# A change to a kernel

A Trainium2 kernel in Tile. Each change is traced through the code before it is run; then its result is given, and at the end why.

## The inputs

From the reference program:

~~~python
D_MODEL = 2048
BATCH = 1
SEQ = 512
DEPTH = 1
N_MIXERS = 2
GRID_W = 64
NA_HEADS = 16
NA_HEAD_DIM = D_MODEL // NA_HEADS
WIN_H = 8
WIN_W = 16
ML_PROJ_FACTOR = 2
ML_INNER = ML_PROJ_FACTOR * D_MODEL
ML_HEADS = 4
ML_HEAD_DIM = ML_INNER // ML_HEADS
ML_QKV_BLOCK = 4
ML_CONV_K = 4
ML_CHUNK = 64
MLP_HIDDEN = 4 * D_MODEL
RMS_EPS = 1e-6
LN_EPS = 1e-5
kernel_name = 'hybrid_natten_mlstm_encoder'
_drawn_inputs = setup_inputs
def setup_inputs(seed: int = 0) -> dict:
    key = jax.random.key(seed)
    ks = iter(jax.random.split(key, 32))
    nrm = lambda shape, s: jax.random.normal(next(ks), shape, jnp.float32) * s
    n_a = (DEPTH + N_MIXERS - 1) // N_MIXERS
    n_m = DEPTH // N_MIXERS
    D, I, NH = D_MODEL, ML_INNER, ML_HEADS
    f_bias = jnp.tile(jnp.linspace(3.0, 6.0, NH, dtype=jnp.float32), 2)
    return {
        'x': nrm((BATCH, SEQ, D), 1.0),
        'norm_mix': 1.0 + nrm((DEPTH, D), 0.02),
        'norm_mlp': 1.0 + nrm((DEPTH, D), 0.02),
        'na_w_qkv': nrm((n_a, D, 3 * D), D ** -0.5),
        'na_q_gain': 1.0 + nrm((n_a, NA_HEAD_DIM), 0.02),
        'na_k_gain': 1.0 + nrm((n_a, NA_HEAD_DIM), 0.02),
        'na_rel_bias': nrm((n_a, NA_HEADS, 2 * WIN_H - 1, 2 * WIN_W - 1), 0.1),
        'na_w_o': nrm((n_a, D, D), D ** -0.5),
        'ml_w_up': nrm((n_m, D, 2 * I), D ** -0.5),
        'ml_conv_w': nrm((n_m, ML_CONV_K, I), ML_CONV_K ** -0.5),
        'ml_conv_b': nrm((n_m, I), 0.02),
        'ml_w_q': nrm((n_m, I // ML_QKV_BLOCK, ML_QKV_BLOCK, ML_QKV_BLOCK), ML_QKV_BLOCK ** -0.5),
        'ml_w_k': nrm((n_m, I // ML_QKV_BLOCK, ML_QKV_BLOCK, ML_QKV_BLOCK), ML_QKV_BLOCK ** -0.5),
        'ml_w_v': nrm((n_m, I // ML_QKV_BLOCK, ML_QKV_BLOCK, ML_QKV_BLOCK), ML_QKV_BLOCK ** -0.5),
        'ml_w_ig': nrm((n_m, 3 * I, 2 * NH), (3 * I) ** -0.5),
        'ml_b_ig': nrm((n_m, 2 * NH), 0.1),
        'ml_w_fg': nrm((n_m, 3 * I, 2 * NH), (3 * I) ** -0.5),
        'ml_b_fg': f_bias[None, :] + nrm((n_m, 2 * NH), 0.1),
        'ml_out_norm': 1.0 + nrm((n_m, I), 0.02),
        'ml_skip': 1.0 + nrm((n_m, I), 0.02),
        'ml_w_down': nrm((n_m, I, D), I ** -0.5),
        'mlp_w1': nrm((DEPTH, D, MLP_HIDDEN), D ** -0.5),
        'mlp_w2': nrm((DEPTH, MLP_HIDDEN, D), MLP_HIDDEN ** -0.5),
    }
def setup_inputs(seed=0):
    import zlib
    import numpy as np
    out = dict(_drawn_inputs(seed))
    spreads = {}
    factors = {'norm_mix': 8.0,
     'norm_mlp': 8.889,
     'na_q_gain': 8.0,
     'na_k_gain': 8.0,
     'na_rel_bias': 3.809}
    for name, (base, spread) in spreads.items():
        noise = np.random.default_rng([zlib.crc32(name.encode()), seed]).standard_normal(out[name].shape)
        drawn = base * np.exp(spread * noise) if base else spread * noise
        out[name] = __import__('jax').numpy.asarray(drawn.astype(out[name].dtype))
    for name, factor in factors.items():
        out[name] = (out[name] * factor).astype(out[name].dtype)
    return out
~~~

## The kernel

This version passes the check below.

~~~python
from contextlib import ExitStack
import numpy as np
import concourse.bass as bass
import concourse.tile as tile
from concourse import mybir
from concourse.masks import make_identity
from concourse._compat import with_exitstack
F32 = mybir.dt.float32
F32R = mybir.dt.float32r
AF = mybir.ActivationFunctionType
ALU = mybir.AluOpType
AX = mybir.AxisListType
P = 128
T = 512
D = 2048
KT = D // P
ROWS, COLS = 8, 64
HEADS = 16
WIN_W = 16
HID = 8192
NCH = HID // D
QB = 4
CPB = COLS // QB
KW = 256
KSTART = (0, 64, 192, 256)
BOFF = (16, 8, 8, 0)
VOFF = (0, 128, 64, 192, 320, 256, 384)
VTILE = ((0, 1), (2, 3), (3, 4), (5, 6))
BW = 48 * ROWS
EPS = 1e-6
SCALE = float(P) ** -0.5
NEG = -3.0e38
def window_masks():
    m = np.full((QB, P, KW), NEG, np.float32)
    for b in range(QB):
        for cl in range(CPB):
            c = b * CPB + cl
            c0 = min(max(c - WIN_W // 2, 0), COLS - WIN_W)
            k0 = c0 - KSTART[b] // ROWS
            m[b, cl * ROWS:(cl + 1) * ROWS, k0 * ROWS:(k0 + WIN_W) * ROWS] = 0.0
    return m
@with_exitstack
def natten_mlp_kernel(ctx, tc, x, norm_mix, norm_mlp, w_qkv, q_gain, k_gain, bias, masks, w_o, w1, w2, out):
    nc = tc.nc
    const = ctx.enter_context(tc.tile_pool(name="const", bufs=1))
    act = ctx.enter_context(tc.tile_pool(name="act", bufs=16))
    res = ctx.enter_context(tc.tile_pool(name="res", bufs=16))
    work = ctx.enter_context(tc.tile_pool(name="work", bufs=32))
    raw = ctx.enter_context(tc.tile_pool(name="raw", bufs=2))
    hl = ctx.enter_context(tc.tile_pool(name="hl", bufs=4))
    small = ctx.enter_context(tc.tile_pool(name="small", bufs=4))
    pmm = ctx.enter_context(tc.tile_pool(name="pmm", bufs=3, space=bass.MemoryType.PSUM))
    pat = ctx.enter_context(tc.tile_pool(name="pat", bufs=5, space=bass.MemoryType.PSUM))
    def wtile(name, dt=F32):
        return work.tile([P, T], dt, tag="w", name=name)
    def bank(name):
        return pat.tile([P, T], F32, tag="b", name=name)
    ident = const.tile([P, P], F32, name="ident")
    make_identity(nc, ident)
    ones = const.tile([P, P], F32, name="ones")
    nc.vector.memset(ones, 1.0 / P)
    ones_r = const.tile([P, P], F32R, name="ones_r")
    nc.vector.tensor_copy(out=ones_r, in_=ones)
    onesd = const.tile([P, P], F32, name="onesd")
    nc.vector.memset(onesd, 1.0 / D)
    onesd_r = const.tile([P, P], F32R, name="onesd_r")
    nc.vector.tensor_copy(out=onesd_r, in_=onesd)
    eps = const.tile([P, 1], F32, name="eps")
    nc.vector.memset(eps, EPS)
    g_mix = const.tile([P, KT], F32, name="g_mix")
    g_mlp = const.tile([P, KT], F32, name="g_mlp")
    g_q = const.tile([P, 1], F32, name="g_q")
    g_k = const.tile([P, 1], F32, name="g_k")
    for dst, src in ((g_mix, norm_mix), (g_mlp, norm_mlp), (g_q, q_gain), (g_k, k_gain)):
        nc.gpsimd.dma_start(out=dst, in_=src.rearrange("(k p) -> p k", p=P))
    x_v = x.rearrange("(r j c) d -> j c r d", r=ROWS, j=QB)
    out_v = out.rearrange("(r j c) d -> j c r d", r=ROWS, j=QB)
    def load_x(n):
        t = raw.tile([P, QB, T], F32, tag="raw", name=f"x_{n}")
        for j in range(QB):
            nc.scalar.dma_start(out=t[:, j, :], in_=x_v[j, :, :, n * T:(n + 1) * T])
        return t
    def transposed(src, cols, name):
        ps = bank(name)
        for j in range(QB):
            nc.tensor.transpose(out=ps[:, j * P:(j + 1) * P], in_=src[:, j, cols], identity=ident)
        return ps
    def split(src, name):
        h = wtile(f"{name}h", F32R)
        l = wtile(f"{name}l", F32R)
        nc.scalar.activation(h, src, AF.Copy)
        nc.vector.tensor_tensor(out=l, in0=src, in1=h.bitcast(F32), op=ALU.subtract)
        return h, l
    def load_w(src, name):
        t = raw.tile([P, KT, P], F32, tag="raw", name=f"w_{name}")
        nc.sync.dma_start(out=t, in_=src.rearrange("(k p) n -> p k n", p=P))
        parts = []
        for i in range(4):
            h = hl.tile([P, 4, P], F32R, tag="wh", name=f"wh_{name}_{i}")
            l = hl.tile([P, 4, P], F32R, tag="wl", name=f"wl_{name}_{i}")
            s = t[:, 4 * i:4 * i + 4, :]
            nc.scalar.activation(h, s, AF.Copy)
            nc.vector.tensor_tensor(out=l, in0=s, in1=h.bitcast(F32), op=ALU.subtract)
            parts.append((h, l))
        return parts
    def product(src, a, name):
        w = load_w(src, name)
        ps = pmm.tile([P, T], F32, tag="mm", name=f"mm_{name}")
        for k in range(KT):
            h, l = w[k // 4]
            ah, al = a[k]
            nc.tensor.matmul(out=ps, lhsT=h[:, k % 4, :], rhs=ah, start=(k == 0), stop=False)
            nc.tensor.matmul(out=ps, lhsT=h[:, k % 4, :], rhs=al, start=False, stop=False)
            nc.tensor.matmul(out=ps, lhsT=l[:, k % 4, :], rhs=ah, start=False, stop=(k == KT - 1))
        return ps
    def rsqrt_mean(sq, ones_t, name, pool_out=None):
        sh, sl = split(sq, f"sq_{name}")
        ms = bank(f"ms_{name}")
        nc.tensor.matmul(out=ms, lhsT=ones_t, rhs=sh, start=True, stop=False)
        nc.tensor.matmul(out=ms, lhsT=ones_t, rhs=sl, start=False, stop=True)
        ln = wtile(f"ln_{name}")
        nc.scalar.activation(ln, ms, AF.Ln, bias=eps)
        y = wtile(f"y_{name}")
        nc.scalar.activation(y, ln, AF.Exp, scale=-0.5)
        u = wtile(f"u_{name}")
        nc.vector.scalar_tensor_tensor(out=u, in0=y, scalar=-0.5, in1=y, op0=ALU.mult, op1=ALU.mult)
        v = wtile(f"v_{name}")
        nc.vector.scalar_tensor_tensor(out=v, in0=ms, scalar=eps, in1=u, op0=ALU.add, op1=ALU.mult)
        r = pool_out if pool_out is not None else wtile(f"r_{name}")
        nc.vector.scalar_tensor_tensor(out=r, in0=v, scalar=1.5, in1=y, op0=ALU.add, op1=ALU.mult)
        return r
    xa = []
    sqa = const.tile([P, T], F32, name="sqa")
    for n in range(4):
        t = load_x(n)
        for m in range(4):
            k = 4 * n + m
            ps = transposed(t, slice(m * P, (m + 1) * P), f"xt_{k}")
            h = act.tile([P, T], F32R, tag="h", name=f"xh_{k}")
            l = act.tile([P, T], F32R, tag="l", name=f"xl_{k}")
            nc.scalar.activation(h, ps, AF.Copy, scale=g_mix[:, k:k + 1])
            nc.vector.scalar_tensor_tensor(out=l, in0=ps, scalar=g_mix[:, k:k + 1], in1=h.bitcast(F32),
                                           op0=ALU.mult, op1=ALU.subtract)
            if k == 0:
                nc.scalar.activation(sqa, ps, AF.Square)
            else:
                sq = wtile(f"xsq_{k}")
                nc.scalar.activation(sq, ps, AF.Square)
                nc.gpsimd.tensor_tensor(out=sqa, in0=sqa, in1=sq, op=ALU.add)
            xa.append((h, l))
    rstd = const.tile([P, T], F32, name="rstd")
    rsqrt_mean(sqa, onesd_r, "x", rstd)
    mask = [wtile(f"mask_{i}") for i in range(2)]
    for i in range(2):
        nc.gpsimd.dma_start(out=mask[i].rearrange("p (b k) -> p b k", b=2),
                            in_=masks[2 * i:2 * i + 2].rearrange("b p k -> p b k"))
    def qk_head(h, off, gain, name):
        ps = product(w_qkv[:, off + h * P:off + (h + 1) * P], xa, f"{name}{h}")
        q = wtile(f"{name}_{h}")
        nc.vector.tensor_tensor(out=q, in0=ps, in1=rstd, op=ALU.mult)
        sq = wtile(f"{name}s_{h}")
        nc.scalar.activation(sq, q, AF.Square)
        r = rsqrt_mean(sq, ones_r, f"{name}{h}")
        qn = wtile(f"{name}n_{h}")
        nc.vector.scalar_tensor_tensor(out=qn, in0=q, scalar=gain, in1=r, op0=ALU.mult, op1=ALU.mult)
        return split(qn, f"{name}n_{h}")
    def v_head(h):
        ps = product(w_qkv[:, 2 * D + h * P:2 * D + (h + 1) * P], xa, f"v{h}")
        vt = wtile(f"vt_{h}")
        nc.vector.tensor_tensor(out=vt, in0=ps, in1=rstd, op=ALU.mult)
        parts = []
        for g in range(2):
            offs = VOFF[4 * g:4 * g + 4]
            n = len(offs) * P
            pv = bank(f"pv_{h}_{g}")
            for i, o in enumerate(offs):
                nc.tensor.transpose(out=pv[:, i * P:(i + 1) * P], in_=vt[:, o:o + P], identity=ident)
            vh = wtile(f"vh_{h}_{g}", F32R)
            vl = wtile(f"vl_{h}_{g}", F32R)
            nc.scalar.activation(vh[:, :n], pv[:, :n], AF.Copy)
            nc.vector.tensor_tensor(out=vl[:, :n], in0=pv[:, :n], in1=vh[:, :n].bitcast(F32), op=ALU.subtract)
            parts.append((vh, vl))
        return parts
    def attend(h, q, k, v):
        bt = wtile(f"bt_{h}")
        nc.gpsimd.dma_start(out=bt[:, :BW], in_=bias[h])
        o = bank(f"o_{h}")
        for pr in range(2):
            bm = wtile(f"bm_{h}_{pr}")
            for i in range(2):
                b = 2 * pr + i
                nc.vector.tensor_tensor(out=bm[:, i * KW:(i + 1) * KW], in0=mask[pr][:, i * KW:(i + 1) * KW],
                                        in1=bt[:, BOFF[b] * ROWS:BOFF[b] * ROWS + KW], op=ALU.add)
            s = bank(f"s_{h}_{pr}")
            for i in range(2):
                b = 2 * pr + i
                qs, ks, os = slice(b * P, (b + 1) * P), slice(KSTART[b], KSTART[b] + KW), slice(i * KW, (i + 1) * KW)
                nc.tensor.matmul(out=s[:, os], lhsT=q[0][:, qs], rhs=k[0][:, ks], start=True, stop=False)
                nc.tensor.matmul(out=s[:, os], lhsT=q[0][:, qs], rhs=k[1][:, ks], start=False, stop=False)
                nc.tensor.matmul(out=s[:, os], lhsT=q[1][:, qs], rhs=k[0][:, ks], start=False, stop=True)
            t = wtile(f"t_{h}_{pr}")
            nc.vector.scalar_tensor_tensor(out=t, in0=s, scalar=SCALE, in1=bm, op0=ALU.mult, op1=ALU.add)
            nm = small.tile([P, 2], F32, tag="nm", name=f"nm_{h}_{pr}")
            nc.vector.tensor_reduce(out=nm, in_=t.rearrange("p (b k) -> p b k", b=2), axis=AX.X, op=ALU.max, negate=True)
            sm = small.tile([P, 2], F32, tag="sm", name=f"sm_{h}_{pr}")
            e = wtile(f"e_{h}_{pr}")
            for i in range(2):
                nc.scalar.activation(e[:, i * KW:(i + 1) * KW], t[:, i * KW:(i + 1) * KW], AF.Exp,
                                     bias=nm[:, i:i + 1], accum_out=sm[:, i:i + 1])
            rs = small.tile([P, 2], F32, tag="rs", name=f"rs_{h}_{pr}")
            nc.vector.reciprocal(out=rs, in_=sm)
            p = wtile(f"p_{h}_{pr}")
            for i in range(2):
                nc.vector.tensor_scalar(out=p[:, i * KW:(i + 1) * KW], in0=e[:, i * KW:(i + 1) * KW],
                                        scalar1=rs[:, i:i + 1], scalar2=None, op0=ALU.mult)
            pt = bank(f"pt_{h}_{pr}")
            for i in range(4):
                nc.tensor.transpose(out=pt[:, i * P:(i + 1) * P], in_=p[:, i * P:(i + 1) * P], identity=ident)
            ph = wtile(f"ph_{h}_{pr}", F32R)
            pl = wtile(f"pl_{h}_{pr}", F32R)
            nc.scalar.activation(ph, pt, AF.Copy)
            nc.vector.tensor_tensor(out=pl, in0=pt, in1=ph.bitcast(F32), op=ALU.subtract)
            for i in range(2):
                b = 2 * pr + i
                qs = slice(b * P, (b + 1) * P)
                for n in range(2):
                    vi = VTILE[b][n]
                    vh, vl = (z[:, (vi % 4) * P:(vi % 4 + 1) * P] for z in v[vi // 4])
                    ks = slice((2 * i + n) * P, (2 * i + n + 1) * P)
                    nc.tensor.matmul(out=o[:, qs], lhsT=vh, rhs=ph[:, ks], start=(n == 0), stop=False)
                    nc.tensor.matmul(out=o[:, qs], lhsT=vh, rhs=pl[:, ks], start=False, stop=False)
                    nc.tensor.matmul(out=o[:, qs], lhsT=vl, rhs=ph[:, ks], start=False, stop=(n == 1))
        r = res.tile([P, T], F32, tag="r", name=f"at_{h}")
        nc.scalar.activation(r, o, AF.Copy)
        return r
    heads = []
    for h in range(HEADS):
        q = qk_head(h, 0, g_q, "q")
        k = qk_head(h, D, g_k, "k")
        v = v_head(h)
        heads.append(attend(h, q, k, v))
    oa = [split(heads[h], f"oa_{h}") for h in range(HEADS)]
    xb = []
    acc = []
    for f in range(KT):
        if f % 4 == 0:
            xr = load_x(f // 4)
        ps = product(w_o[:, f * P:(f + 1) * P], oa, f"o{f}")
        px = transposed(xr, slice((f % 4) * P, (f % 4 + 1) * P), f"xr_{f}")
        xt = small.tile([P, T], F32, tag="xt", name=f"xr_{f}", bufs=1)
        nc.scalar.activation(xt, px, AF.Copy)
        a = res.tile([P, T], F32, tag="r", name=f"acc_{f}")
        nc.vector.tensor_tensor(out=a, in0=ps, in1=xt, op=ALU.add)
        if f == 0:
            nc.scalar.activation(sqa, a, AF.Square)
        else:
            sq = small.tile([P, T], F32, tag="xt", name=f"asq_{f}", bufs=1)
            nc.scalar.activation(sq, a, AF.Square)
            nc.gpsimd.tensor_tensor(out=sqa, in0=sqa, in1=sq, op=ALU.add)
        h = act.tile([P, T], F32R, tag="h", name=f"ah_{f}")
        l = act.tile([P, T], F32R, tag="l", name=f"al_{f}")
        nc.scalar.activation(h, a, AF.Copy, scale=g_mlp[:, f:f + 1])
        nc.vector.scalar_tensor_tensor(out=l, in0=a, scalar=g_mlp[:, f:f + 1], in1=h.bitcast(F32),
                                       op0=ALU.mult, op1=ALU.subtract)
        xb.append((h, l))
        acc.append(a)
    rstd2 = const.tile([P, T], F32, name="rstd2")
    for c in range(NCH):
        ha = []
        for n in range(KT):
            col = (c * KT + n) * P
            ps = product(w1[:, col:col + P], xb, f"h{c}_{n}")
            if c == 0 and n == 0:
                rsqrt_mean(sqa, onesd_r, "a", rstd2)
            z = small.tile([P, T], F32, tag="z", name=f"z_{c}_{n}", bufs=2)
            nc.vector.scalar_tensor_tensor(out=z, in0=ps, scalar=0.0, in1=rstd2, op0=ALU.max, op1=ALU.mult)
            nc.scalar.activation(z, z, AF.Square)
            ha.append(split(z, f"ha_{c}_{n}"))
        for f in range(KT):
            ps = product(w2[c * D:(c + 1) * D, f * P:(f + 1) * P], ha, f"y{c}_{f}")
            nc.vector.tensor_tensor(out=acc[f], in0=acc[f], in1=ps, op=ALU.add)
            if c == NCH - 1:
                py = bank(f"py_{f}")
                for j in range(QB):
                    nc.tensor.transpose(out=py[:, j * P:(j + 1) * P], in_=acc[f][:, j * P:(j + 1) * P], identity=ident)
                y = small.tile([P, QB, P], F32, tag="z", name=f"yo_{f}", bufs=2)
                nc.scalar.activation(y.rearrange("p j d -> p (j d)"), py, AF.Copy)
                for j in range(QB):
                    nc.scalar.dma_start(out=out_v[j, :, :, f * P:(f + 1) * P], in_=y[:, j, :])
def kernel(**inputs):
    import concourse.bacc as bacc
    from concourse.bass_utils import run_bass_kernel_spmd
    a = {k: np.asarray(v) for k, v in inputs.items()}
    rb = a["na_rel_bias"][0]
    wide = np.zeros((HEADS, rb.shape[1], 63), np.float32)
    wide[:, :, 16:47] = rb
    cl = np.arange(CPB)[:, None, None, None]
    r = np.arange(ROWS)[None, :, None, None]
    u = np.arange(48)[None, None, :, None]
    i = np.arange(ROWS)[None, None, None, :]
    bias = wide[:, i - r + 7 + 0 * u + 0 * cl, u - cl + 15 + 0 * r + 0 * i].reshape(HEADS, P, BW)
    ins = {
        "x": a["x"].reshape(T, D),
        "norm_mix": a["norm_mix"].reshape(D),
        "norm_mlp": a["norm_mlp"].reshape(D),
        "w_qkv": a["na_w_qkv"][0],
        "q_gain": a["na_q_gain"].reshape(P),
        "k_gain": a["na_k_gain"].reshape(P),
        "bias": bias,
        "masks": window_masks(),
        "w_o": a["na_w_o"][0],
        "w1": a["mlp_w1"][0],
        "w2": a["mlp_w2"][0],
    }
    nc = bacc.Bacc("TRN2", target_bir_lowering=False, num_devices=1)
    arrays, args = {}, []
    for name, v in ins.items():
        v = np.ascontiguousarray(v)
        arrays[f"in_{name}"] = v
        args.append(nc.dram_tensor(f"in_{name}", v.shape, mybir.dt.from_np(v.dtype), kind="ExternalInput").ap())
    out = nc.dram_tensor("out_0", (T, D), F32, kind="ExternalOutput").ap()
    with tile.TileContext(nc) as tc:
        natten_mlp_kernel(tc, *args, out)
    res = run_bass_kernel_spmd(nc, [arrays], core_ids=[0])
    return res.results[0]["out_0"].reshape(a["x"].shape)
~~~

## The check

Each version is built for the chip and then run in the instruction-level simulator with its race detector on. The run must end, and the outputs must be finite and agree with the reference within bounds. A version can fail by a data race, a semaphore race, a deadlock, NaN or inf, wrong values, a read of memory that it has not written, or a refusal by the build. The simulator fills memory that was never written with NaN and refuses most reads of bytes that still belong to an earlier tile. Tile gives a tile its slot at its first write; tiles of one tag take their slots in the order in which the code first writes them, while other ready work may be reordered; a deadlock over slots is found when the kernel is built.

## Change 1, to the kernel above

~~~diff
--- before.py
+++ after.py
@@ -21,32 +21,33 @@
 NCH = HID // D
 QB = 4
 CPB = COLS // QB
-KW = 256
-KSTART = (0, 64, 192, 256)
-BOFF = (16, 8, 8, 0)
-VOFF = (0, 128, 64, 192, 320, 256, 384)
-VTILE = ((0, 1), (2, 3), (3, 4), (5, 6))
+NPC = 4
+KTP = KT // NPC
 BW = 48 * ROWS
 EPS = 1e-6
 SCALE = float(P) ** -0.5
 NEG = -3.0e38
 def window_masks():
-    m = np.full((QB, P, KW), NEG, np.float32)
-    for b in range(QB):
+    def mask(block, first, width):
+        m = np.full((P, width * ROWS), NEG, np.float32)
         for cl in range(CPB):
-            c = b * CPB + cl
-            c0 = min(max(c - WIN_W // 2, 0), COLS - WIN_W)
-            k0 = c0 - KSTART[b] // ROWS
-            m[b, cl * ROWS:(cl + 1) * ROWS, k0 * ROWS:(k0 + WIN_W) * ROWS] = 0.0
-    return m
+            c0 = min(max(block * CPB + cl - WIN_W // 2, 0), COLS - WIN_W) - first
+            m[cl * ROWS:(cl + 1) * ROWS, c0 * ROWS:(c0 + WIN_W) * ROWS] = 0.0
+        return m
+    return np.concatenate([mask(0, 0, 32), mask(3, 32, 32)], axis=1), mask(1, 0, 48)
+class Unit:
+    def __init__(self, name, src, act, done, early=False):
+        self.name, self.src, self.act, self.done, self.early = name, src, act, done, early
+        self.raw, self.parts, self.ps, self.piece = {}, {}, None, None
 @with_exitstack
-def natten_mlp_kernel(ctx, tc, x, norm_mix, norm_mlp, w_qkv, q_gain, k_gain, bias, masks, w_o, w1, w2, out):
+def natten_mlp_kernel(ctx, tc, x, norm_mix, norm_mlp, w_qkv, q_gain, k_gain, bias, mask_ends, mask_inner,
+                      w_o, w1, w2, out):
     nc = tc.nc
     const = ctx.enter_context(tc.tile_pool(name="const", bufs=1))
-    act = ctx.enter_context(tc.tile_pool(name="act", bufs=16))
-    res = ctx.enter_context(tc.tile_pool(name="res", bufs=16))
+    act = ctx.enter_context(tc.tile_pool(name="act", bufs=KT))
+    res = ctx.enter_context(tc.tile_pool(name="res", bufs=KT))
     work = ctx.enter_context(tc.tile_pool(name="work", bufs=32))
-    raw = ctx.enter_context(tc.tile_pool(name="raw", bufs=2))
+    raw = ctx.enter_context(tc.tile_pool(name="raw", bufs=5))
     hl = ctx.enter_context(tc.tile_pool(name="hl", bufs=4))
     small = ctx.enter_context(tc.tile_pool(name="small", bufs=4))
     pmm = ctx.enter_context(tc.tile_pool(name="pmm", bufs=3, space=bass.MemoryType.PSUM))
@@ -55,238 +56,327 @@
         return work.tile([P, T], dt, tag="w", name=name)
     def bank(name):
         return pat.tile([P, T], F32, tag="b", name=name)
+    def ttile(name):
+        return small.tile([P, T], F32, tag="t", name=name, bufs=1)
+    nc.scalar.preload_act_table_set("natural_log_exp_and_others")
     ident = const.tile([P, P], F32, name="ident")
     make_identity(nc, ident)
-    ones = const.tile([P, P], F32, name="ones")
-    nc.vector.memset(ones, 1.0 / P)
-    ones_r = const.tile([P, P], F32R, name="ones_r")
-    nc.vector.tensor_copy(out=ones_r, in_=ones)
-    onesd = const.tile([P, P], F32, name="onesd")
-    nc.vector.memset(onesd, 1.0 / D)
-    onesd_r = const.tile([P, P], F32R, name="onesd_r")
-    nc.vector.tensor_copy(out=onesd_r, in_=onesd)
+    ones_r = {}
+    for n in (P, D):
+        tmp = ttile(f"ones_{n}")
+        nc.vector.memset(tmp[:, :P], 1.0 / n)
+        ones_r[n] = const.tile([P, P], F32R, name=f"ones_r_{n}")
+        nc.vector.tensor_copy(out=ones_r[n], in_=tmp[:, :P])
     eps = const.tile([P, 1], F32, name="eps")
     nc.vector.memset(eps, EPS)
     g_mix = const.tile([P, KT], F32, name="g_mix")
     g_mlp = const.tile([P, KT], F32, name="g_mlp")
     g_q = const.tile([P, 1], F32, name="g_q")
     g_k = const.tile([P, 1], F32, name="g_k")
-    for dst, src in ((g_mix, norm_mix), (g_mlp, norm_mlp), (g_q, q_gain), (g_k, k_gain)):
+    for dst, src in ((g_mix, norm_mix), (g_q, q_gain), (g_k, k_gain), (g_mlp, norm_mlp)):
         nc.gpsimd.dma_start(out=dst, in_=src.rearrange("(k p) -> p k", p=P))
     x_v = x.rearrange("(r j c) d -> j c r d", r=ROWS, j=QB)
     out_v = out.rearrange("(r j c) d -> j c r d", r=ROWS, j=QB)
-    def load_x(n):
-        t = raw.tile([P, QB, T], F32, tag="raw", name=f"x_{n}")
-        for j in range(QB):
-            nc.scalar.dma_start(out=t[:, j, :], in_=x_v[j, :, :, n * T:(n + 1) * T])
-        return t
-    def transposed(src, cols, name):
+    def transposed(srcs, name):
         ps = bank(name)
-        for j in range(QB):
-            nc.tensor.transpose(out=ps[:, j * P:(j + 1) * P], in_=src[:, j, cols], identity=ident)
+        for j, s in enumerate(srcs):
+            nc.tensor.transpose(out=ps[:, j * P:(j + 1) * P], in_=s, identity=ident)
         return ps
-    def split(src, name):
-        h = wtile(f"{name}h", F32R)
-        l = wtile(f"{name}l", F32R)
+    def pair(in_act, name):
+        if in_act:
+            return (act.tile([P, T], F32R, tag="h", name=f"{name}h"), act.tile([P, T], F32R, tag="l", name=f"{name}l"))
+        return wtile(f"{name}h", F32R), wtile(f"{name}l", F32R)
+    def split(src, name, in_act=False):
+        h, l = pair(in_act, name)
         nc.scalar.activation(h, src, AF.Copy)
         nc.vector.tensor_tensor(out=l, in0=src, in1=h.bitcast(F32), op=ALU.subtract)
         return h, l
-    def load_w(src, name):
-        t = raw.tile([P, KT, P], F32, tag="raw", name=f"w_{name}")
-        nc.sync.dma_start(out=t, in_=src.rearrange("(k p) n -> p k n", p=P))
-        parts = []
-        for i in range(4):
-            h = hl.tile([P, 4, P], F32R, tag="wh", name=f"wh_{name}_{i}")
-            l = hl.tile([P, 4, P], F32R, tag="wl", name=f"wl_{name}_{i}")
-            s = t[:, 4 * i:4 * i + 4, :]
-            nc.scalar.activation(h, s, AF.Copy)
-            nc.vector.tensor_tensor(out=l, in0=s, in1=h.bitcast(F32), op=ALU.subtract)
-            parts.append((h, l))
-        return parts
-    def product(src, a, name):
-        w = load_w(src, name)
-        ps = pmm.tile([P, T], F32, tag="mm", name=f"mm_{name}")
-        for k in range(KT):
-            h, l = w[k // 4]
-            ah, al = a[k]
-            nc.tensor.matmul(out=ps, lhsT=h[:, k % 4, :], rhs=ah, start=(k == 0), stop=False)
-            nc.tensor.matmul(out=ps, lhsT=h[:, k % 4, :], rhs=al, start=False, stop=False)
-            nc.tensor.matmul(out=ps, lhsT=l[:, k % 4, :], rhs=ah, start=False, stop=(k == KT - 1))
-        return ps
-    def rsqrt_mean(sq, ones_t, name, pool_out=None):
-        sh, sl = split(sq, f"sq_{name}")
-        ms = bank(f"ms_{name}")
-        nc.tensor.matmul(out=ms, lhsT=ones_t, rhs=sh, start=True, stop=False)
-        nc.tensor.matmul(out=ms, lhsT=ones_t, rhs=sl, start=False, stop=True)
-        ln = wtile(f"ln_{name}")
-        nc.scalar.activation(ln, ms, AF.Ln, bias=eps)
-        y = wtile(f"y_{name}")
-        nc.scalar.activation(y, ln, AF.Exp, scale=-0.5)
-        u = wtile(f"u_{name}")
-        nc.vector.scalar_tensor_tensor(out=u, in0=y, scalar=-0.5, in1=y, op0=ALU.mult, op1=ALU.mult)
-        v = wtile(f"v_{name}")
-        nc.vector.scalar_tensor_tensor(out=v, in0=ms, scalar=eps, in1=u, op0=ALU.add, op1=ALU.mult)
-        r = pool_out if pool_out is not None else wtile(f"r_{name}")
-        nc.vector.scalar_tensor_tensor(out=r, in0=v, scalar=1.5, in1=y, op0=ALU.add, op1=ALU.mult)
-        return r
+    def split_gain(src, gain, name, in_act=False):
+        h, l = pair(in_act, name)
+        nc.scalar.activation(h, src, AF.Copy, scale=gain)
+        nc.vector.scalar_tensor_tensor(out=l, in0=src, scalar=gain, in1=h.bitcast(F32),
+                                       op0=ALU.mult, op1=ALU.subtract)
+        return h, l
+    side = []
+    pos = [0]
+    def later(lag, fn):
+        side.append((pos[0] + lag, fn))
+    def run_side(until):
+        while True:
+            due = sorted((s for s in side if s[0] <= until), key=lambda s: s[0])
+            if not due:
+                return
+            for s in due:
+                side.remove(s)
+                s[1]()
+    def load_raw(u, i):
+        if u.early:
+            t = work.tile([P, KTP, P], F32, tag="w", name=f"w_{u.name}_{i}")
+            nc.sync.dma_start(out=t, in_=u.src[i * KTP * P:(i + 1) * KTP * P].rearrange("(k p) n -> p k n", p=P))
+            u.raw[i] = t
+        elif i % 2 == 0:
+            t = raw.tile([P, 2 * KTP, P], F32, tag="raw", name=f"w_{u.name}_{i}")
+            nc.sync.dma_start(out=t, in_=u.src[i * KTP * P:(i + 2) * KTP * P].rearrange("(k p) n -> p k n", p=P))
+            u.raw[i], u.raw[i + 1] = t[:, :KTP], t[:, KTP:]
+    def split_raw(u, i):
+        h = hl.tile([P, KTP, P], F32R, tag="wh", name=f"wh_{u.name}_{i}")
+        l = hl.tile([P, KTP, P], F32R, tag="wl", name=f"wl_{u.name}_{i}")
+        s = u.raw.pop(i)
+        nc.scalar.activation(h, s, AF.Copy)
+        nc.vector.tensor_tensor(out=l, in0=s, in1=h.bitcast(F32), op=ALU.subtract)
+        u.parts[i] = (h, l)
+    def multiply(u, i):
+        if u.ps is None:
+            u.ps = pmm.tile([P, T], F32, tag="mm", name=f"mm_{u.name}")
+        h, l = u.parts.pop(i)
+        for kk in range(KTP):
+            k = i * KTP + kk
+            ah, al = u.act[k]
+            nc.tensor.matmul(out=u.ps, lhsT=h[:, kk, :], rhs=ah, start=(k == 0), stop=False)
+            nc.tensor.matmul(out=u.ps, lhsT=h[:, kk, :], rhs=al, start=False, stop=False)
+            nc.tensor.matmul(out=u.ps, lhsT=l[:, kk, :], rhs=ah, start=False, stop=(k == KT - 1))
+    def run(chunks):
+        AHEAD, LOAD = 3, 10
+        loaded = prepared = 0
+        for n, (u, i, before) in enumerate(chunks):
+            if before is not None:
+                before()
+            while loaded < min(n + LOAD + 1, len(chunks)):
+                load_raw(*chunks[loaded][:2])
+                loaded += 1
+            while prepared < min(n + AHEAD + 1, len(chunks)):
+                split_raw(*chunks[prepared][:2])
+                prepared += 1
+            multiply(u, i)
+            pos[0] += 1
+            if u.piece is not None:
+                u.piece(i)
+            if i == NPC - 1:
+                u.done(u.ps)
+            run_side(pos[0])
+    def rsqrt_mean(sq, n, name, r, then, lag=2, in_act=False):
+        sh, sl = split(sq, f"sq_{name}", in_act)
+        def sums():
+            ms = bank(f"ms_{name}")
+            nc.tensor.matmul(out=ms, lhsT=ones_r[n], rhs=sh, start=True, stop=False)
+            nc.tensor.matmul(out=ms, lhsT=ones_r[n], rhs=sl, start=False, stop=True)
+            y = act.tile([P, T], F32, tag="h", name=f"y_{name}") if in_act else wtile(f"y_{name}")
+            nc.scalar.activation(y, ms, AF.Ln, bias=eps)
+            nc.scalar.activation(y, y, AF.Exp, scale=-0.5)
+            nc.vector.scalar_tensor_tensor(out=r, in0=y, scalar=-0.5, in1=y, op0=ALU.mult, op1=ALU.mult)
+            nc.vector.scalar_tensor_tensor(out=r, in0=ms, scalar=eps, in1=r, op0=ALU.add, op1=ALU.mult)
+            nc.vector.scalar_tensor_tensor(out=r, in0=r, scalar=1.5, in1=y, op0=ALU.add, op1=ALU.mult)
+            if then is not None:
+                then()
+        later(lag, sums)
     xa = []
     sqa = const.tile([P, T], F32, name="sqa")
-    for n in range(4):
-        t = load_x(n)
-        for m in range(4):
-            k = 4 * n + m
-            ps = transposed(t, slice(m * P, (m + 1) * P), f"xt_{k}")
-            h = act.tile([P, T], F32R, tag="h", name=f"xh_{k}")
-            l = act.tile([P, T], F32R, tag="l", name=f"xl_{k}")
-            nc.scalar.activation(h, ps, AF.Copy, scale=g_mix[:, k:k + 1])
-            nc.vector.scalar_tensor_tensor(out=l, in0=ps, scalar=g_mix[:, k:k + 1], in1=h.bitcast(F32),
-                                           op0=ALU.mult, op1=ALU.subtract)
-            if k == 0:
-                nc.scalar.activation(sqa, ps, AF.Square)
-            else:
-                sq = wtile(f"xsq_{k}")
-                nc.scalar.activation(sq, ps, AF.Square)
-                nc.gpsimd.tensor_tensor(out=sqa, in0=sqa, in1=sq, op=ALU.add)
-            xa.append((h, l))
-    rstd = const.tile([P, T], F32, name="rstd")
-    rsqrt_mean(sqa, onesd_r, "x", rstd)
-    mask = [wtile(f"mask_{i}") for i in range(2)]
-    for i in range(2):
-        nc.gpsimd.dma_start(out=mask[i].rearrange("p (b k) -> p b k", b=2),
-                            in_=masks[2 * i:2 * i + 2].rearrange("b p k -> p b k"))
-    def qk_head(h, off, gain, name):
-        ps = product(w_qkv[:, off + h * P:off + (h + 1) * P], xa, f"{name}{h}")
-        q = wtile(f"{name}_{h}")
-        nc.vector.tensor_tensor(out=q, in0=ps, in1=rstd, op=ALU.mult)
-        sq = wtile(f"{name}s_{h}")
-        nc.scalar.activation(sq, q, AF.Square)
-        r = rsqrt_mean(sq, ones_r, f"{name}{h}")
-        qn = wtile(f"{name}n_{h}")
-        nc.vector.scalar_tensor_tensor(out=qn, in0=q, scalar=gain, in1=r, op0=ALU.mult, op1=ALU.mult)
-        return split(qn, f"{name}n_{h}")
-    def v_head(h):
-        ps = product(w_qkv[:, 2 * D + h * P:2 * D + (h + 1) * P], xa, f"v{h}")
-        vt = wtile(f"vt_{h}")
-        nc.vector.tensor_tensor(out=vt, in0=ps, in1=rstd, op=ALU.mult)
-        parts = []
-        for g in range(2):
-            offs = VOFF[4 * g:4 * g + 4]
-            n = len(offs) * P
-            pv = bank(f"pv_{h}_{g}")
-            for i, o in enumerate(offs):
-                nc.tensor.transpose(out=pv[:, i * P:(i + 1) * P], in_=vt[:, o:o + P], identity=ident)
-            vh = wtile(f"vh_{h}_{g}", F32R)
-            vl = wtile(f"vl_{h}_{g}", F32R)
-            nc.scalar.activation(vh[:, :n], pv[:, :n], AF.Copy)
-            nc.vector.tensor_tensor(out=vl[:, :n], in0=pv[:, :n], in1=vh[:, :n].bitcast(F32), op=ALU.subtract)
-            parts.append((vh, vl))
-        return parts
-    def attend(h, q, k, v):
-        bt = wtile(f"bt_{h}")
-        nc.gpsimd.dma_start(out=bt[:, :BW], in_=bias[h])
-        o = bank(f"o_{h}")
-        for pr in range(2):
-            bm = wtile(f"bm_{h}_{pr}")
-            for i in range(2):
-                b = 2 * pr + i
-                nc.vector.tensor_tensor(out=bm[:, i * KW:(i + 1) * KW], in0=mask[pr][:, i * KW:(i + 1) * KW],
-                                        in1=bt[:, BOFF[b] * ROWS:BOFF[b] * ROWS + KW], op=ALU.add)
-            s = bank(f"s_{h}_{pr}")
-            for i in range(2):
-                b = 2 * pr + i
-                qs, ks, os = slice(b * P, (b + 1) * P), slice(KSTART[b], KSTART[b] + KW), slice(i * KW, (i + 1) * KW)
-                nc.tensor.matmul(out=s[:, os], lhsT=q[0][:, qs], rhs=k[0][:, ks], start=True, stop=False)
-                nc.tensor.matmul(out=s[:, os], lhsT=q[0][:, qs], rhs=k[1][:, ks], start=False, stop=False)
-                nc.tensor.matmul(out=s[:, os], lhsT=q[1][:, qs], rhs=k[0][:, ks], start=False, stop=True)
-            t = wtile(f"t_{h}_{pr}")
-            nc.vector.scalar_tensor_tensor(out=t, in0=s, scalar=SCALE, in1=bm, op0=ALU.mult, op1=ALU.add)
-            nm = small.tile([P, 2], F32, tag="nm", name=f"nm_{h}_{pr}")
-            nc.vector.tensor_reduce(out=nm, in_=t.rearrange("p (b k) -> p b k", b=2), axis=AX.X, op=ALU.max, negate=True)
-            sm = small.tile([P, 2], F32, tag="sm", name=f"sm_{h}_{pr}")
-            e = wtile(f"e_{h}_{pr}")
-            for i in range(2):
-                nc.scalar.activation(e[:, i * KW:(i + 1) * KW], t[:, i * KW:(i + 1) * KW], AF.Exp,
-                                     bias=nm[:, i:i + 1], accum_out=sm[:, i:i + 1])
-            rs = small.tile([P, 2], F32, tag="rs", name=f"rs_{h}_{pr}")
-            nc.vector.reciprocal(out=rs, in_=sm)
-            p = wtile(f"p_{h}_{pr}")
-            for i in range(2):
-                nc.vector.tensor_scalar(out=p[:, i * KW:(i + 1) * KW], in0=e[:, i * KW:(i + 1) * KW],
-                                        scalar1=rs[:, i:i + 1], scalar2=None, op0=ALU.mult)
-            pt = bank(f"pt_{h}_{pr}")
-            for i in range(4):
-                nc.tensor.transpose(out=pt[:, i * P:(i + 1) * P], in_=p[:, i * P:(i + 1) * P], identity=ident)
-            ph = wtile(f"ph_{h}_{pr}", F32R)
-            pl = wtile(f"pl_{h}_{pr}", F32R)
-            nc.scalar.activation(ph, pt, AF.Copy)
-            nc.vector.tensor_tensor(out=pl, in0=pt, in1=ph.bitcast(F32), op=ALU.subtract)
-            for i in range(2):
-                b = 2 * pr + i
-                qs = slice(b * P, (b + 1) * P)
-                for n in range(2):
-                    vi = VTILE[b][n]
-                    vh, vl = (z[:, (vi % 4) * P:(vi % 4 + 1) * P] for z in v[vi // 4])
-                    ks = slice((2 * i + n) * P, (2 * i + n + 1) * P)
-                    nc.tensor.matmul(out=o[:, qs], lhsT=vh, rhs=ph[:, ks], start=(n == 0), stop=False)
-                    nc.tensor.matmul(out=o[:, qs], lhsT=vh, rhs=pl[:, ks], start=False, stop=False)
-                    nc.tensor.matmul(out=o[:, qs], lhsT=vl, rhs=ph[:, ks], start=False, stop=(n == 1))
-        r = res.tile([P, T], F32, tag="r", name=f"at_{h}")
-        nc.scalar.activation(r, o, AF.Copy)
-        return r
-    heads = []
+    rstd = const.tile([P, T], F32, tag="rstd", name="rstd")
+    def add_squares(k, src, sq):
+        nc.scalar.activation(sqa if k == 0 else sq, src, AF.Square)
+        if k:
+            nc.gpsimd.tensor_tensor(out=sqa, in0=sqa, in1=sq, op=ALU.add)
+    xt = {}
+    def load_x(n):
+        for j in range(QB):
+            xt[n, j] = wtile(f"x_{n}_{j}")
+            nc.scalar.dma_start(out=xt[n, j], in_=x_v[j, :, :, n * T:(n + 1) * T])
+    def enter_x(n):
+        def go():
+            for m in range(KTP):
+                k = n * KTP + m
+                ps = transposed([xt[n, j][:, m * P:(m + 1) * P] for j in range(QB)], f"xt_{k}")
+                xa.append(split_gain(ps, g_mix[:, k:k + 1], f"x{k}", in_act=True))
+                add_squares(k, ps, wtile(f"xsq_{k}") if k else None)
+            if n == 3:
+                rsqrt_mean(sqa, D, "x", rstd, None)
+        return go
+    masks = [wtile("mask_ends"), wtile("mask_inner")]
+    bts = {}
+    def load_bias(h):
+        if h < HEADS:
+            bts[h] = wtile(f"bt_{h}")
+            nc.gpsimd.dma_start(out=bts[h][:, :BW], in_=bias[h])
+    oa = [None] * HEADS
+    class Head:
+        def __init__(self, h):
+            self.h = h
+        def qk_done(self, which, gain):
+            def done(ps):
+                name = f"{which}{self.h}"
+                q = wtile(f"{name}r")
+                nc.vector.tensor_tensor(out=q, in0=ps, in1=rstd, op=ALU.mult)
+                sq = wtile(f"{name}s")
+                nc.scalar.activation(sq, q, AF.Square)
+                r = wtile(f"{name}n")
+                def then():
+                    nc.vector.scalar_tensor_tensor(out=r, in0=q, scalar=gain, in1=r, op0=ALU.mult, op1=ALU.mult)
+                    setattr(self, which, split(r, name))
+                rsqrt_mean(sq, P, name, r, then)
+            return done
+        def v_done(self, ps):
+            h = self.h
+            self.vt = wtile(f"vt_{h}")
+            nc.vector.tensor_tensor(out=self.vt, in0=ps, in1=rstd, op=ALU.mult)
+            self.bm = [wtile(f"bm_{h}_{i}") for i in range(2)]
+            bt = bts.pop(h)
+            me, mi = masks
+            nc.vector.tensor_tensor(out=self.bm[0][:, :256], in0=me[:, :256], in1=bt[:, 128:384], op=ALU.add)
+            nc.vector.tensor_tensor(out=self.bm[0][:, 256:], in0=me[:, 256:], in1=bt[:, 0:256], op=ALU.add)
+            nc.vector.tensor_tensor(out=self.bm[1][:, :BW], in0=mi[:, :BW], in1=bt[:, :BW], op=ALU.add)
+            load_bias(h + 1)
+            self.p = {}
+            later(1, self.values)
+            later(1, lambda: self.scores(0, ((0, 0, 256, 0), (3, 256, 256, 256))))
+            later(2, lambda: self.scores(1, ((1, 0, 384, 0),)))
+            later(3, lambda: self.scores(2, ((2, 128, 384, 0),)))
+            later(6, self.probabilities)
+            later(8, self.mix)
+        def values(self):
+            pv = transposed([self.vt[:, j * P:(j + 1) * P] for j in range(QB)], f"pv_{self.h}")
+            self.v = split(pv, f"v{self.h}")
+        def scores(self, n, blocks):
+            h, width = self.h, sum(w for _, _, w, _ in blocks)
+            s = bank(f"s_{h}_{n}")
+            for b, k0, w, o in blocks:
+                q, k = ([z[:, b * P:(b + 1) * P] for z in self.q], [z[:, k0:k0 + w] for z in self.k])
+                nc.tensor.matmul(out=s[:, o:o + w], lhsT=q[0], rhs=k[0], start=True, stop=False)
+                nc.tensor.matmul(out=s[:, o:o + w], lhsT=q[0], rhs=k[1], start=False, stop=False)
+                nc.tensor.matmul(out=s[:, o:o + w], lhsT=q[1], rhs=k[0], start=False, stop=True)
+            m = len(blocks)
+            t = wtile(f"t_{h}_{n}")
+            nc.vector.scalar_tensor_tensor(out=t[:, :width], in0=s[:, :width], scalar=SCALE,
+                                           in1=self.bm[min(n, 1)][:, :width], op0=ALU.mult, op1=ALU.add)
+            st = small.tile([P, 6], F32, tag="st", name=f"st_{h}_{n}", bufs=8)
+            nc.vector.tensor_reduce(out=st[:, 0:m], in_=t[:, :width].rearrange("p (b k) -> p b k", b=m),
+                                    axis=AX.X, op=ALU.max, negate=True)
+            for i, (_, _, w, o) in enumerate(blocks):
+                nc.scalar.activation(t[:, o:o + w], t[:, o:o + w], AF.Exp, bias=st[:, i:i + 1],
+                                     accum_out=st[:, 2 + i:3 + i])
+            nc.vector.reciprocal(out=st[:, 4:4 + m], in_=st[:, 2:2 + m])
+            for i, (b, _, w, o) in enumerate(blocks):
+                nc.vector.tensor_scalar(out=t[:, o:o + w], in0=t[:, o:o + w], scalar1=st[:, 4 + i:5 + i],
+                                        scalar2=None, op0=ALU.mult)
+                self.p[b] = t[:, o:o + w]
+        def probabilities(self):
+            h, p = self.h, self.p
+            tiles = ((1, (0, 1, 2)), (2, (1, 2, 3)), (0, (0, 1)), (3, (2, 3)))
+            first = (0, 0, 1, 2)
+            self.pt = []
+            ps = None
+            for n, blocks in tiles:
+                if n != 3:
+                    ps, o = bank(f"pt_{h}_{n}"), 0
+                o0 = o
+                for b in blocks:
+                    k = (n - first[b]) * P
+                    nc.tensor.transpose(out=ps[:, o:o + P], in_=p[b][:, k:k + P], identity=ident)
+                    o += P
+                self.pt.append((n, blocks[0] * P, o0, o))
+                if n != 0:
+                    ph = wtile(f"ph_{h}_{n}", F32R)
+                    pl = wtile(f"pl_{h}_{n}", F32R)
+                    nc.scalar.activation(ph[:, :o], ps[:, :o], AF.Copy)
+                    nc.vector.tensor_tensor(out=pl[:, :o], in0=ps[:, :o], in1=ph[:, :o].bitcast(F32), op=ALU.subtract)
+                    if n == 3:
+                        self.pt[2] += (ph, pl)
+                    self.pt[-1] += (ph, pl)
+        def mix(self):
+            h = self.h
+            o = bank(f"o_{h}")
+            vh, vl = self.v
+            for i, (n, q0, o0, o1, ph, pl) in enumerate(self.pt):
+                dst = o[:, q0:q0 + o1 - o0]
+                vs = slice(n * P, (n + 1) * P)
+                last = i == len(self.pt) - 1
+                nc.tensor.matmul(out=dst, lhsT=vh[:, vs], rhs=ph[:, o0:o1], start=(i == 0), stop=False, skip_group_check=True)
+                nc.tensor.matmul(out=dst, lhsT=vh[:, vs], rhs=pl[:, o0:o1], start=False, stop=False, skip_group_check=True)
+                nc.tensor.matmul(out=dst, lhsT=vl[:, vs], rhs=ph[:, o0:o1], start=False, stop=last, skip_group_check=True)
+            r = res.tile([P, T], F32, tag="r", name=f"at_{h}")
+            nc.scalar.activation(r, o, AF.Copy)
+            heads_out.append(r)
+            if h == HEADS - 1:
+                enter_heads(h, HEADS)
+    heads_out = []
+    def enter_heads(h0, h1):
+        for h in range(h0, h1):
+            oa[h] = split(heads_out[h], f"oa_{h}", in_act=True)
+    head_units = []
     for h in range(HEADS):
-        q = qk_head(h, 0, g_q, "q")
-        k = qk_head(h, D, g_k, "k")
-        v = v_head(h)
-        heads.append(attend(h, q, k, v))
-    oa = [split(heads[h], f"oa_{h}") for h in range(HEADS)]
-    xb = []
-    acc = []
-    for f in range(KT):
-        if f % 4 == 0:
-            xr = load_x(f // 4)
-        ps = product(w_o[:, f * P:(f + 1) * P], oa, f"o{f}")
-        px = transposed(xr, slice((f % 4) * P, (f % 4 + 1) * P), f"xr_{f}")
-        xt = small.tile([P, T], F32, tag="xt", name=f"xr_{f}", bufs=1)
-        nc.scalar.activation(xt, px, AF.Copy)
-        a = res.tile([P, T], F32, tag="r", name=f"acc_{f}")
-        nc.vector.tensor_tensor(out=a, in0=ps, in1=xt, op=ALU.add)
-        if f == 0:
-            nc.scalar.activation(sqa, a, AF.Square)
-        else:
-            sq = small.tile([P, T], F32, tag="xt", name=f"asq_{f}", bufs=1)
-            nc.scalar.activation(sq, a, AF.Square)
-            nc.gpsimd.tensor_tensor(out=sqa, in0=sqa, in1=sq, op=ALU.add)
-        h = act.tile([P, T], F32R, tag="h", name=f"ah_{f}")
-        l = act.tile([P, T], F32R, tag="l", name=f"al_{f}")
-        nc.scalar.activation(h, a, AF.Copy, scale=g_mlp[:, f:f + 1])
-        nc.vector.scalar_tensor_tensor(out=l, in0=a, scalar=g_mlp[:, f:f + 1], in1=h.bitcast(F32),
-                                       op0=ALU.mult, op1=ALU.subtract)
-        xb.append((h, l))
-        acc.append(a)
-    rstd2 = const.tile([P, T], F32, name="rstd2")
+        hd = Head(h)
+        early = h == 0
+        head_units.append([
+            Unit(f"q{h}", w_qkv[:, h * P:(h + 1) * P], xa, hd.qk_done("q", g_q), early),
+            Unit(f"k{h}", w_qkv[:, D + h * P:D + (h + 1) * P], xa, hd.qk_done("k", g_k), early),
+            Unit(f"v{h}", w_qkv[:, 2 * D + h * P:2 * D + (h + 1) * P], xa, hd.v_done, early),
+        ])
+    head_units[-1][2].piece = lambda i: enter_heads(i * KTP, min((i + 1) * KTP, HEADS - 1))
+    xb, acc, xr = [], [], {}
+    def o_done(f):
+        def done(ps):
+            px = transposed([xr[f][:, j * P:(j + 1) * P] for j in range(QB)], f"px_{f}")
+            t = ttile(f"xt_{f}")
+            nc.scalar.activation(t, px, AF.Copy)
+            a = res.tile([P, T], F32, tag="r", name=f"acc_{f}")
+            nc.vector.tensor_tensor(out=a, in0=ps, in1=t, op=ALU.add)
+            xb.append(split_gain(a, g_mlp[:, f:f + 1], f"a{f}"))
+            add_squares(f, a, ttile(f"asq_{f}") if f else None)
+            acc.append(a)
+            if f == KT - 1:
+                rsqrt_mean(sqa, D, "a", rstd2, None, lag=3, in_act=True)
+        return done
+    rstd2 = rstd
+    def load_xr(f):
+        def go():
+            xr[f] = raw.tile([P, T], F32, tag="xr", name=f"xr_{f}", bufs=1)
+            for j in range(QB):
+                nc.sync.dma_start(out=xr[f][:, j * P:(j + 1) * P], in_=x_v[j, :, :, f * P:(f + 1) * P])
+        return go
+    o_units = [Unit(f"o{f}", w_o[:, f * P:(f + 1) * P], oa, o_done(f)) for f in range(KT)]
+    ha = {}
+    def h_done(c, n):
+        def done(ps):
+            z = ttile(f"z_{c}_{n}")
+            nc.vector.scalar_tensor_tensor(out=z, in0=ps, scalar=0.0, in1=rstd2, op0=ALU.max, op1=ALU.mult)
+            nc.scalar.activation(z, z, AF.Square)
+            ha[c].append(split(z, f"ha_{c}_{n}", in_act=True))
+        return done
+    def y_done(c, f):
+        def done(ps):
+            nc.vector.tensor_tensor(out=acc[f], in0=acc[f], in1=ps, op=ALU.add)
+            if c < NCH - 1:
+                return
+            py = transposed([acc[f][:, j * P:(j + 1) * P] for j in range(QB)], f"py_{f}")
+            y = ttile(f"y_{f}")
+            nc.scalar.activation(y, py, AF.Copy)
+            for j in range(QB):
+                nc.scalar.dma_start(out=out_v[j, :, :, f * P:(f + 1) * P], in_=y[:, j * P:(j + 1) * P])
+        return done
+    mlp_units = []
     for c in range(NCH):
-        ha = []
+        ha[c] = []
         for n in range(KT):
             col = (c * KT + n) * P
-            ps = product(w1[:, col:col + P], xb, f"h{c}_{n}")
-            if c == 0 and n == 0:
-                rsqrt_mean(sqa, onesd_r, "a", rstd2)
-            z = small.tile([P, T], F32, tag="z", name=f"z_{c}_{n}", bufs=2)
-            nc.vector.scalar_tensor_tensor(out=z, in0=ps, scalar=0.0, in1=rstd2, op0=ALU.max, op1=ALU.mult)
-            nc.scalar.activation(z, z, AF.Square)
-            ha.append(split(z, f"ha_{c}_{n}"))
+            mlp_units.append(Unit(f"h{c}_{n}", w1[:, col:col + P], xb, h_done(c, n)))
         for f in range(KT):
-            ps = product(w2[c * D:(c + 1) * D, f * P:(f + 1) * P], ha, f"y{c}_{f}")
-            nc.vector.tensor_tensor(out=acc[f], in0=acc[f], in1=ps, op=ALU.add)
-            if c == NCH - 1:
-                py = bank(f"py_{f}")
-                for j in range(QB):
-                    nc.tensor.transpose(out=py[:, j * P:(j + 1) * P], in_=acc[f][:, j * P:(j + 1) * P], identity=ident)
-                y = small.tile([P, QB, P], F32, tag="z", name=f"yo_{f}", bufs=2)
-                nc.scalar.activation(y.rearrange("p j d -> p (j d)"), py, AF.Copy)
-                for j in range(QB):
-                    nc.scalar.dma_start(out=out_v[j, :, :, f * P:(f + 1) * P], in_=y[:, j, :])
+            mlp_units.append(Unit(f"y{c}_{f}", w2[c * D:(c + 1) * D, f * P:(f + 1) * P], ha[c], y_done(c, f)))
+    for n in range(4):
+        load_x(n)
+    chunks = []
+    for i in range(NPC):
+        for n, u in enumerate(head_units[0]):
+            chunks.append((u, i, enter_x(i) if n == 0 else None))
+    for us in head_units[1:]:
+        chunks += [(u, i, None) for u in us for i in range(NPC)]
+    chunks += [(u, i, None) for u in o_units[:3] for i in range(NPC - 1)]
+    for f, u in enumerate(o_units):
+        chunks += [(u, i, load_xr(f) if i == NPC - 1 else None) for i in range(NPC - 1 if f < 3 else 0, NPC)]
+    chunks += [(u, i, None) for u in mlp_units for i in range(NPC)]
+    nc.gpsimd.dma_start(out=masks[0], in_=mask_ends)
+    nc.gpsimd.dma_start(out=masks[1][:, :BW], in_=mask_inner)
+    load_bias(0)
+    run(chunks)
+    run_side(1 << 30)
 def kernel(**inputs):
     import concourse.bacc as bacc
     from concourse.bass_utils import run_bass_kernel_spmd
@@ -299,6 +389,7 @@
     u = np.arange(48)[None, None, :, None]
     i = np.arange(ROWS)[None, None, None, :]
     bias = wide[:, i - r + 7 + 0 * u + 0 * cl, u - cl + 15 + 0 * r + 0 * i].reshape(HEADS, P, BW)
+    mask_ends, mask_inner = window_masks()
     ins = {
         "x": a["x"].reshape(T, D),
         "norm_mix": a["norm_mix"].reshape(D),
@@ -307,7 +398,8 @@
         "q_gain": a["na_q_gain"].reshape(P),
         "k_gain": a["na_k_gain"].reshape(P),
         "bias": bias,
-        "masks": window_masks(),
+        "mask_ends": mask_ends,
+        "mask_inner": mask_inner,
         "w_o": a["na_w_o"][0],
         "w1": a["mlp_w1"][0],
         "w2": a["mlp_w2"][0],
~~~

### Trace

1. Hunks in order.
- Constants: `KW`, `KSTART`, `BOFF`, `VOFF` and `VTILE` go; `NPC = 4`, `KTP = 4`. The masks become [128,512] and [128,384]. `Unit` is added, and `raw` gets 5 slots.
- Body, setup: tag "t" (1 slot), a table preload, `ones_r` made through "t".
- Body, scheduler: `later`, `run_side` and `run` defer tracing by the counter `pos`. Weights arrive in four pieces.
- Body, norm: `rsqrt_mean` defers its `sums`, which writes `r`; `rstd2 = rstd`.
- Body, attention: `Head` with tag "st", new score widths, one accumulation over bank `o`.
- Body, tail: `oa` and `ha` move to `act`, `xb` to `work`, tag "xr" is added, and the chunk list is built.
- Host: two mask inputs.

2. Does SBUF fit? Bytes per partition: act 65536, res 32768, work 65536, hl 16384, raw 5×4096 + 2048 = 22528, small 2048 + 8×32 = 2304, const 512 + 1024 + 224 + 4096 = 5856. The total is 210912. The Trainium skill, "SBUF — State Buffer", gives about 208 KiB usable, 212992 bytes. The old version sums to 212064 by the same count. PSUM stays at 3 + 5 banks. It fits.

3. Chunk order for head 0. `for i in range(NPC): for n, u in enumerate(head_units[0])` gives chunks 0..11 = (q,0), (k,0), (v,0), (q,1), ..., (q,3) at 9, (k,3) at 10, (v,3) at 11. `enter_x(i)` is the `before` of chunks 0, 3, 6, 9. On entry to chunk n, `pos[0]` is n; after `multiply` it is n+1. `xa[4i..4i+3]` is appended before the first `multiply` of piece i, so the activations exist in time.

4. Who writes `rstd` before its first read? The old line `rsqrt_mean(sqa, onesd_r, "x", rstd)` wrote it at once and is removed. The only writers now are the three `scalar_tensor_tensor(out=r, ...)` lines inside `sums`.
- Chunk 9, `pos` = 9: `enter_x(3)` calls `rsqrt_mean(sqa, D, "x", rstd, None)`. It traces only the split, and `later(lag, sums)` with lag 2 stores due position 11.
- Chunk 9 continues: `multiply`, `pos[0] += 1` gives 10, `i == NPC - 1` holds, and `u.done(u.ps)` traces `nc.vector.tensor_tensor(out=q, in0=ps, in1=rstd, op=ALU.mult)`.
- `run_side(10)` takes `s[0] <= until`; 11 is not due.
- Chunk 10: `pos` = 11, and `u.done` of k0 runs before `run_side(pos[0])`, so it traces the same read of `rstd`.
- `run_side(11)` then traces `sums` for "x", the first write of `rstd`.
Both reads precede every write in the trace, so neither has a writer to depend on. `rstd` has its own tag in `const`, and no memset or DMA fills it. q0 and k0 read 2048 bytes per partition that nothing has written. The order is fixed by the Python tracing, not by timing. v0 at chunk 11 comes after the write and is sound.

5. Remaining deferrals of head 0. The `sums` of q0 is due at 12 and that of k0 at 13. `v_done` at `pos` 12 puts `values` and `scores(0)` at 13. The k0 entry was appended earlier and `sorted` is stable, so `self.k` is set before `scores` uses it. For a later head starting at a: q's `sums` is due at a+6, k's at a+10, and `v_done` runs at a+12. No Python error arises here.

6. The second norm: the same gap? `o_done(15)` runs at `pos` = p and `lag=3` gives p+3. h0_0 has four chunks, so its `done` runs at p+4, after `run_side(p+3)`. The last head read of `rstd` lies far earlier. The tiles `sh` and `y` (tag "h") and `sl` (tag "l") take slots that `oa` frees after the o15 matmuls, which closes this case.

7. Entry of `oa`. Let s be the index of the first o chunk; v15 finishes at `pos` = s. `piece(3)` splits heads 12..14 at s, and head 14's `mix` ran at (s−12)+8 = s−4. Each piece takes four "h" and four "l" slots just after v15's last read of those `xa` tiles. Head 15's `mix` is due at s+8 and sets `oa[15]`; its first reader is (o0,3) at chunk s+9. Units o0..o2 hold the three `pmm` slots, and o3 starts at s+12, after o0's `done`.

8. Slot pressure.
- "w" at the start: 16 x tiles, 2 masks, `bt_0` and 11 early weights make 30; `xsq` tiles free after one add, and `xt[0,*]` after `enter_x(0)`.
- "wh", "wl": pieces n..n+3 fill the 4 slots.
- "raw": the load at chunk s+4 is a sixth tile and needs `split_raw` of s+7, which needs `multiply` of s+3, already traced. The load at s+6 needs the split of s+9, which needs `multiply` of s+5. Neither chain returns to the sync queue.
- - "w" in the MLP: `xb` takes all 32, and `h_done` and `y_done` take no "w" tile.
No cycle appears in these counts.

9. Masks and bias. Block 1 has window start 8+cl from column 0. Block 2 has 24+cl from key 128 (column 16), again 8+cl, so `bm[1]` serves both. The old pair KSTART 64, BOFF 8 moves to start 0, offset 0, matching `bt[:, :BW]`. Blocks 0 and 3 use `bt[:, 128:384]` and `bt[:, 0:256]`, that is BOFF 16 and 0. Every `:width` read stays within the written 512 or 384 columns.

10. `probabilities` and `mix`. `first = (0, 0, 1, 2)` matches key starts 0, 0, 128, 256. Key tiles 0 and 3 share one bank (columns 0:256 and 256:512), and `self.pt[2] += (ph, pl)` completes the entry for tile 0. In `mix`, `start=(i == 0)` writes columns 0:384. The Trainium skill, "PSUM — Partial Sum Buffer", states that the first flag clears the bits of the whole bank, and later matmuls add where set and overwrite where clear. Tile 2 on 128:512 adds on 128:384 and overwrites 384:512; tiles 0 and 3 add. Each block receives its two or three key tiles. GpSimd's add touches only SBUF tiles.

11. Forecast. Steps 2 and 5–10 close. Step 4 stands on every schedule: q0 and k0 read `rstd` before `sums` first writes it, and this comes before any attention work. The expected report is a read of memory never written. A refusal at build for a tile without a slot, or NaN carried through head 0 into the output, are the less likely forms of the same fault.

Verdict before the run: it reads memory that it has not written, or goes out of bounds (chance of passing: 3 in 100).

### Result

The version read memory that it had not written, or went out of bounds.

~~~text
RuntimeError: Attempt to read data for sbuf tensor rstd_107 (id: 17) accessed memory that's uninitialized
~~~

## Trying a fix

Step 4 found this fault: `rstd_107` is the `rstd` that q0 and k0 read at positions 10 and 11, before the deferred `sums` writes it. The repair must trace that write before chunk 9's `u.done`; only this norm needs it.

~~~diff
--- before.py
+++ after.py
@@ -190,5 +190,6 @@
                 add_squares(k, ps, wtile(f"xsq_{k}") if k else None)
             if n == 3:
-                rsqrt_mean(sqa, D, "x", rstd, None)
+                rsqrt_mean(sqa, D, "x", rstd, None, lag=0)
+                run_side(pos[0])
         return go
     masks = [wtile("mask_ends"), wtile("mask_inner")]
~~~

With `lag=0` the entry is due at 9, and `run_side(9)` inside `enter_x(3)` traces all of `sums` before q0, k0 or v0 reads `rstd`. Nothing else is queued then. The same tiles are used two positions earlier, so no space is added, and the early weights have been split by chunk 9, leaving free "w" slots. The remaining risk is a fault in attention or the tail that the first stop hid. Chance of passing: 87 in 100.

The patched version passed the check.

The run confirms that both reads now follow a traced write and that no later fault shows in the simulator; it was not run on a chip. The patch cures the fault with real order. It gives up the two-position deferral of this one norm, so its sums come before q0's last piece. Another place is `run`: `run_side(pos[0])` ahead of `u.done(u.ps)`, with this lag cut to 1 (not run).

## Why change 1 failed

The rule comes from the code: a deferred write exists only once `run_side` traces it, and a read traced earlier has no writer to wait on when that write is the tile's first. Before the change, the inline call `rsqrt_mean(sqa, onesd_r, "x", rstd)` ahead of every head protected these lines.

A chip would be harmed: by the code, q0 and k0 are scaled by stale SBUF bytes. The later per-token normalization cancels, up to `eps`, only a positive finite factor that is the same on all 128 partitions of a token's column; stale bytes need not be, so head 0 would in general be corrupted (not run).

The trace in hindsight. The forecast was right, and step 4 decided it. One sentence of step 7 is false: not every piece takes four "h" and four "l" slots, since `min((i + 1) * KTP, HEADS - 1)` gives `piece(3)` only heads 12..14, three of each; this does not touch the forecast. In step 1, "Weights arrive in four pieces" fits the loads of head 0 alone: `load_raw` brings in every other unit by two transfers of two pieces each, and only the splits and multiplies go by four.

Step 2 rested on a guess that the tiles in `const` named through `name=` take separate slots; the total 210912 follows under it. Step 8 counted "w" at the start and in the MLP, and not through the head loop. Its "raw" count left out two more loads that are a sixth tile, those traced at chunks s−4 and s−2; they wait for the splits of s−1 and s+1, whose own slots come from traced multiplies.

The first result settles the doubts of step 11: the build gave a program, so no refusal and no slot deadlock, and the read was refused before NaN spread. That run stopped early, so steps 9 and 10 are supported only by the patched version, which passed in the simulator with those lines unchanged.

To carry over. When a change defers the tracing of a producer through a counter-driven queue, compute the position at which the write is traced and compare it with each reader's position, including whether a callback runs before or after the queue is drained in the same trip. The first, specially interleaved units need their own count.
